# A change to a kernel

A Trainium2 kernel in raw Bass. Each change is traced through the code before it is run; then its result is given, and at the end why.

## The inputs

From the reference program:

~~~python
D_MODEL = 1024
BATCH = 1
SEQ = 256
DEPTH = 2
N_MIXERS = 2
N_ATTN_LAYERS = (DEPTH + 1) // 2
N_SSM_LAYERS = DEPTH // 2
HEAD_DIM = 64
N_HEADS = D_MODEL // (2 * HEAD_DIM)
Q_BLOCK = 128
REL_BUCKETS = 32
REL_MAX_DIST = 128
GROUP_CH = 16
GROUPS = D_MODEL // GROUP_CH
SSM_STATE = 64
SSM_CHUNK = 128
D_FF = 2816
FFN_RESIDUAL = 0.5
PLE_DIM = 256
N_NORMS = 8
RMS_EPS = 1e-6
NEG_INF = -1e30
DEPTH_2 = 1
N_Q_HEADS = 8
N_KV_HEADS = 2
WINDOW = 128
ATT_BLOCK = 128
N_BUCKETS = 32
MAX_DISTANCE = 128
REC_HEADS = 4
REC_KEY_DIM = 128
REC_VAL_DIM = 128
REC_CHUNK = 64
EPS = 1e-6
ATT_Q_W = N_Q_HEADS * HEAD_DIM
ATT_KV_W = N_KV_HEADS * HEAD_DIM
REC_K_W = REC_HEADS * REC_KEY_DIM
REC_V_W = REC_HEADS * REC_VAL_DIM
IN_W = ATT_Q_W + 2 * ATT_KV_W + 2 * REC_K_W + 2 * REC_V_W + 2 * D_MODEL
_drawn_inputs = setup_inputs
def setup_inputs(seed=0):
    out = dict(first_inputs(seed))
    for name, value in second_inputs(seed + 1).items():
        if name != "x":
            out[name + "_2"] = value
    return out
def setup_inputs(seed=0):
    import zlib
    import numpy as np
    out = dict(_drawn_inputs(seed))
    spreads = {}
    factors = {'ssm_lam_re': 64.0,
     'ssm_b_re': 2.856,
     'ssm_b_im': 2.865,
     'ssm_c_re': 2.846,
     'ssm_c_im': 2.875,
     'ssm_b_glu': 8.0,
     'rel_bias_2': 3.139,
     'norm_ffn1_2': 6.564,
     'norm_mix_2': 4.636,
     'attn_sinks_2': 64.0,
     'rec_norm_2': 34.198,
     'norm_ffn2_2': 6.859,
     'norm_ple_2': 64.0,
     'w_ple_gate_2': 2.921}
    for name, (base, spread) in spreads.items():
        noise = np.random.default_rng([zlib.crc32(name.encode()), seed]).standard_normal(out[name].shape)
        drawn = base * np.exp(spread * noise) if base else spread * noise
        out[name] = __import__('jax').numpy.asarray(drawn.astype(out[name].dtype))
    for name, factor in factors.items():
        out[name] = (out[name] * factor).astype(out[name].dtype)
    return out
~~~

## The kernel

This version passes the check below. Parts that the changes do not touch are left out, as marked.

~~~python
import math
from contextlib import ExitStack
import numpy as np
import concourse.bass as bass
from concourse import mybir
D = 1024
S = 256
FF = 2816
NF = FF // 128
U = 2048
HU = U // 2
NRAW = 2
NSPLIT = 4
# ... lines 14 to 22 left out
ATTN_AT, PLE_AT, GLU_AT, MIX_AT = 66, (164, 322, 518), 240, 398
# ... lines 24 to 31 left out
PLACED, STORED = 5, 12
# ... lines 33 to 37 left out
LINEARS = ("ffn0", "v0", "v2", "v3", "wo", "ffn1", "proj0", "gate0", "ffn2", "glu1", "glu2", "ffn3", "proj1", "gate1", "ffn4",
           "w_out", "ffn5", "proj2", "gate2")
BEFORE = ("", "ffn0", "wo", "ffn1", "gate0", "ffn2", "glu2", "ffn3", "gate1", "ffn4", "w_out", "ffn5", "gate2")
# ... lines 41 to 43 left out
LO, HI = slice(0, 512), slice(512, D)
def up_at(n, j):
    return FFN_AT[n] + (4 + 6 * (j - 1) if j else 0)
def down_at(n, f):
# ... lines 48 to 54 stand in the diff
SCORE_AT = [j + 2 for j in QK_AT]
def up_bank(n, j):
    return (0, 4)[min(j, 1)] if n != 1 else (4, 6)[min(j, 1)]
def turn_bank(n):
# ... lines 59 to 73 left out
def counts(per):
# ... lines 75 to 77 left out
    return lambda k, h, i=None: base[k] + h * per[k] + (per[k] if i is None else i + 1)
N_SQ1 = [2 * (k in POST) for k in range(N_SET)]
n_sq_first = counts([n + 2 for n in N_SQ1])
def n_sq(k, h, i=None):
# ... lines 82 to 84 left out
    i = n + 1 if i is None else i
    return n_sq_first(k, 0, 0) + (h * n + i if i < n else n + 2 * h + i)
n_yg = counts(N_SQ1)
n_x = counts([0] + [2] * 12)
# ... lines 89 to 91 left out
n_tr = counts([1 if k == PLACED else 0 if k == STORED else 2 for k in range(N_SET)])
n_part = counts([2 * (k in GATED) for k in range(N_SET)])
n_ev = counts([0 if k in (PLACED, STORED) else 2 for k in range(N_SET)])
# ... lines 95 to 97 left out
    def wait_ge(self, s, n):
        if self.seen.get(id(s), 0) < n:
            self.seen[id(s)] = n
            self.e.wait_ge(s, n)
class Weave:
# ... lines 103 to 106 left out
    def fill(self, n=1):
        while n and self.tasks:
            t = self.tasks.pop(0)
            if next(t, t) is not t:
# ... lines 111 to 120 left out
class Ahead:
    def __init__(self):
        self.n, self.done = 0, -1
    def upto(self, v):
        while self.n <= min(v + AHEAD, N_HALF - 1) and (self.n < NSPLIT or self.n - NSPLIT <= self.done):
            self.n += 1
            yield self.n - 1
def program(nc, w, rows, cols, pT, b1c, ssm_s, ssm_b, ssm_c, ssm_cc, oh, idn, eo, x, out, scr):
# ... lines 129 to 132 left out
    with ctx:
# ... lines 134 to 138 left out
        whi = sb("whi", [128, NSPLIT, HU], f32r)
        wlo = sb("wlo", [128, NSPLIT, HU], f32r)
        X = sb("X", [128, 2, D])
        xn = sb("xn", [128, 2, D])
# ... lines 143 to 150 left out
        gr = sb("gr", [128, 2, D])
# ... lines 152 to 161 left out
        PS = ctx.enter_context(nc.psum_tensor("PS", [128, 8, 512], f32))
# ... lines 163 to 182 left out
        def groups(kts, head, tail):
            g = [list(range(head))] + [[k] for k in range(head, kts - tail)] + [list(range(kts - tail, kts))]
# ... lines 185 to 199 left out
        s_hi, s_lo, s_used, s_y, s_half = (sem(n) for n in ("s_hi", "s_lo", "s_used", "s_y", "s_half"))
        s_gu, s_silu, s_hm, s_hT, s_hhi, s_hlo = (sem(n) for n in ("s_gu", "s_silu", "s_hm", "s_hT", "s_hhi", "s_hlo"))
        s_sq, s_yg, s_ms, s_r1, s_X, s_r2, s_xn = (sem(n) for n in ("s_sq", "s_yg", "s_ms", "s_r1", "s_X", "s_r2", "s_xn"))
# ... lines 203 to 213 left out
        s_perm, s_u, s_tg, s_in, s_st, s_ys, s_gelu, s_ghi, s_glo, s_z1, s_z2 = (
            sem(n) for n in ("s_perm", "s_u", "s_tg", "s_in", "s_st", "s_ys", "s_gelu", "s_ghi", "s_glo",
# ... lines 216 to 298 left out
        z1 = cut(2 * D).rearrange("p (h n) -> p h n", h=2)
# ... lines 300 to 349 left out
        M_PAIR = MIX_AT + 38
        PROJECTED = ((1, 0), (1, 2), (1, 4), (0, 0), (0, 2), (0, 4), (1, 6), (0, 6))
        M_OUT = MIX_AT + 46
        def m_half(j):
            return MIX_AT + 18 + 2 * (j + (j > 4) + (j > 6) + (j == 4) + (j == 6))
        def take_turns(k, steps, hooks={}):
            at = [0, 0]
            for i, h in enumerate(ORDER_DEFER if k in DEFER else ORDER):
# ... lines 358 to 362 left out
        def parts_of(u):
            n = HU // len(G_COLS[u])
            return [(slice(n * i, n * i + n), c) for i, c in enumerate(G_COLS[u])]
        def y_ready(q, k, h, low=False):
            name = BEFORE[k]
            if low:
                q.wait_ge(s_half, 2 * [n for n in LINEARS if n[0] != "v"].index(name) + h + 1)
            elif h:
                q.wait_ge(s_used, LAST[name] + 1)
            else:
                q.wait_ge(s_y, LINEARS.index(name) + 1)
        def sync(sp):
            q = Waits(sp)
            at = [1]
            def weights(v):
                while at[0] <= min((v + AHEAD - 1) // 2 + NRAW, N_HALF // 2 - 1):
                    u = at[0]
                    at[0] += 1
                    if u >= NRAW:
                        q.wait_ge(s_lo, 2 * (u - NRAW) + 1)
                        q.wait_ge(s_lo0, 2)
                    sp.dma_start(raw[:, u % NRAW, :], w[u]).then_inc(s_raw[u % NRAW], 16)
            def row(i):
                sp.dma_start(gr[:, i % 2, :], rows[i:i + 1, :].to_broadcast([128, D])).then_inc(s_row[i % 2], 16)
            def settle_rows(k):
                if k:
                    weights(LAST[BEFORE[k]] - 1)
# ... lines 390 to 395 left out
            def bias_in(k):
                if k:
                    q.wait_ge(s_X, n_x(8, 1))
                sp.dma_start(b_tab[0:32, 0:b_nh[k]], b_src[k]).then_inc(l_tab[k], 16)
                sp.dma_start(b_oh[0:32, :], oh).then_inc(l_tab[k], 16)
            def bias_out(k):
                weights(up_at(4 * k, 1) + 3)
                q.wait_ge(s_vec, (2, 5)[k])
                sp.dma_start(scr[k, 0:b_nh[k], :], b_vec[0:b_nh[k], :]).then_inc(s_scr, 16)
                weights(up_at(4 * k, 2) + 2)
                q.wait_ge(s_scr, 16 * k + 16)
                for i, (a, o, n) in enumerate(((0, 0, 256), (256, 128, 128))):
                    src = bass.AP(tensor=scr.tensor, offset=scr.offset + k * 16 * 384 + o, ap=[[1, 128], [384, b_nh[k]], [1, n]])
                    sp.dma_start(big[k][:, :, a:a + n], src).then_inc(l_big[k], 16)
            def ple_in(layer):
                q.wait_ge(s_X, n_x((2, 6, 10)[layer], 1))
# ... lines 412 to 416 left out
            weights(-AHEAD - 1)
            weights(0)
# ... lines 419 to 425 left out
            for i, d in enumerate((z_lre, z_lim, z_ldt, dsk)):
# ... lines 427 to 430 left out
            weights(up_at(1, 0))
            for i, d in enumerate(s_b):
# ... lines 433 to 435 left out
            weights(up_at(2, 0))
            q.wait_ge(s_sq, n_sq(4, 1))
            for i, d in enumerate(c0):
                sp.dma_start(d, ssm_c[i]).then_inc(l_bc, 16)
            weights(LAST["ffn2"] - 1)
# ... lines 441 to 447 stand in the diff
            q.wait_ge(s_z2, 4)
            row(ROW_GLU[1] + 2)
            settle_rows(6)
            ple_in(1)
# ... lines 452 to 459 left out
            weights(N_HALF)
            for h in range(2):
                for i, f in enumerate((LO, HI)):
# ... lines 463 to 465 left out
        def gpsimd(g):
# ... lines 467 to 479 left out
            def post_r(k, h):
                if k in POST:
                    if k == PLACED:
# ... lines 483 to 496 left out
            def link(i, done=s_gc):
                if done is s_gc:
# ... lines 499 to 502 left out
            def clear():
                q.wait_ge(s_X, n_x(2, 1))
# ... lines 505 to 564 left out
            q.wait_ge(s_X, n_x(9, 1))
# ... lines 566 to 570 left out
        def scalar(a):
            q = Waits(a)
            bg, ahead = Weave(), Ahead()
            def use(v):
                for u in ahead.upto(v):
                    if u:
                        q.wait_ge(s_raw[u // 2 % NRAW], 16 * (u // 2 // NRAW + 1))
                    else:
                        q.wait_ge(s_first, 16)
                    if u >= NSPLIT:
                        q.wait_ge(s_used, u - NSPLIT + 1)
                    hi, src = whi[:, u % NSPLIT, :], raw[:, u // 2 % NRAW, u % 2 * HU:u % 2 * HU + HU]
                    if u not in G_COLS:
                        a.activation(hi, src, ACT.Copy).then_inc(s_hi, 1)
                        continue
                    q.wait_ge(l_ct, 16)
                    for f, c in parts_of(u):
                        e = a.activation(hi[:, f], src[:, f], ACT.Copy, scale=ct[:, c:c + 1])
                        if u == 0:
                            e.then_inc(s_hi0, 1)
                    if u:
                        e.then_inc(s_hi, 1)
            def half_unit(v, n=1):
                use(v)
                ahead.done = v
                bg.fill(n)
            def linear(name, kts, head=1, tail=1, finish=None, there=None, n_fill=1):
                v0 = LAST[name] - kts + 1
                for ks in groups(kts, head, tail):
                    for k in ks:
                        use(v0 + k)
                        if there:
                            there(k)
                    if finish and ks[0] == 0:
                        finish()
                    ahead.done = v0 + ks[-1]
                    bg.fill(n_fill)
# ... lines 608 to 628 left out
            def load_table(f):
                q.wait_ge(s_mh, 1)
                a.activation(warm, mh[:, 0:1], f)
            def load_sigmoid(k):
                if k == 5:
                    load_table(ACT.Sigmoid)
            def squares2(k, h):
# ... lines 636 to 638 left out
                for i, f in enumerate((LO, HI)):
                    if k:
                        q.wait_ge(s_X, n_x(k, h, i))
# ... lines 642 to 685 left out
            def ffn(n):
                k = 2 * n
                def silu(j, h):
# ... lines 689 to 691 left out
                    if h:
                        q.wait_ge(s_used, up_at(n, j) + 4)
# ... lines 694 to 698 left out
                def hidden_hi(j):
                    J = NJ * n + j
                    q.wait_ge(s_hT, J + 1)
                    if j >= 2:
                        q.wait_ge(s_used, down_at(n, 2 * j - 3) + 1)
# ... lines 704 to 724 left out
                use(down_at(n, NF - 2))
                use(down_at(n, NF - 1))
# ... lines 727 to 730 left out
            def ple(layer):
                k = (3, 7, 11)[layer]
                v0 = LAST[f"proj{layer}"] - 1
                def projected(h):
                    if h:
                        q.wait_ge(s_used, LAST[f"proj{layer}"] + 1)
# ... lines 737 to 745 left out
                use(v0)
# ... lines 747 to 749 left out
                use(v0 + 1)
                projected(1)
                ahead.done = v0 + 1
                linear(f"gate{layer}", 8, head=2, tail=2, finish=rest, there=load_sigmoid)
            def exponential(h):
# ... lines 755 to 759 left out
                for m in range(2):
                    for c, (l, z) in enumerate(RNG):
# ... lines 762 to 778 left out
            def query_key(h):
                b = 4 + h % 2
                q.wait_ge(s_used, ATTN_AT + QK_AT[h] + 2)
                a.activation(turned(q_t[:, h, :]), in128(PS[:, b, 0:S]), ACT.Copy, scale=0.125)
                a.activation(k_t[:, h, :], PS[:, b, S:2 * S], ACT.Copy).then_inc(s_qk, 1)
            def values(name, bank, cols, out):
                for h in range(2):
                    if h:
                        q.wait_ge(s_used, LAST[name] + 1)
# ... lines 788 to 790 left out
            def attention():
# ... lines 792 to 802 left out
                linear("v0", 4, head=4, tail=0, finish=lambda: evict_hi(1, 1))
                use(ATTN_AT + 4)
                values("v0", 0, slice(0, 512), slice(0, 512))
                for j in range(4, 30):
                    if j == 18:
                        values("v2", 2, slice(0, 256), slice(512, 768))
                    if j == 24:
                        values("v3", 2, slice(256, 512), slice(768, 1024))
                    heads(j)
                    half_unit(ATTN_AT + j)
# ... lines 813 to 815 left out
                for j in (30, 31):
                    use(ATTN_AT + j)
                ahead.done = ATTN_AT + 31
# ... lines 819 to 862 left out
            def s5():
                use(GLU_AT)
                for m in range(2):
                    q.wait_ge(s_sc, 2 * m)
                    q.wait_ge(s_rho, 1)
                    r = rho[:, 16 * m:16 * m + 16][:, :, None]
                    if m == 0:
# ... lines 870 to 875 stand in the diff
                        q.wait_ge(s_ys, 2 * m + g + 1)
                        d = gelu[m][:, 512 * g:512 * g + 512].rearrange("p (v q c) -> p q v c", v=T, q=4)
                        y = PS[:, 4 * m + g, :].rearrange("p (q v c) -> p q v c", v=T, q=4)
                        a.activation(d, y, ACT.Gelu_apprx_tanh).then_inc(s_gelu, 1)
                    for g in range(2):
                        q.wait_ge(s_tg, 2 * m + g + 1)
# ... lines 882 to 889 stand in the diff
                    half_unit(v0[0])
                    half_unit(v0[0] + 1)
                    v0[0] += 2
                    return v0[0]
# ... lines 894 to 955 left out
                def sliding():
                    for j in range(4):
# ... lines 958 to 965 left out
                        for i in range(2):
                            for c, (l, z) in enumerate(RNG):
# ... lines 968 to 986 left out
                for j in range(2):
                    q.wait_ge(s_used, pair())
                    a.activation(fq[:, 2 * j:2 * j + 2, :], two(pair_bank(n)), ACT.Sigmoid).then_inc(m_sf, 1)
                    n += 1
                for j in range(2):
                    q.wait_ge(s_used, pair())
# ... lines 993 to 996 left out
                for j in range(2):
                    q.wait_ge(s_used, pair())
# ... lines 999 to 1001 left out
                q.wait_ge(s_used, v0[0] + 1)
# ... lines 1003 to 1005 left out
                q.wait_ge(s_used, v0[0] + 2)
# ... lines 1007 to 1013 left out
                q.wait_ge(s_used, v0[0])
# ... lines 1015 to 1017 left out
                for j in range(8):
                    while j < 2 and "d" not in done:
                        bg.fill()
                    if j in (4, 6):
                        q.wait_ge(s_used, pair())
# ... lines 1023 to 1027 left out
                    q.wait_ge(s_used, pair())
# ... lines 1029 to 1046 left out
                q.wait_ge(s_used, v0[0])
# ... lines 1048 to 1080 left out
        def vector(v):
# ... lines 1082 to 1084 left out
            def use(u0):
                for u in ahead.upto(u0):
                    if u:
                        q.wait_ge(s_hi, u)
                    hi = whi[:, u % NSPLIT, :]
                    src = raw[:, u // 2 % NRAW, u % 2 * HU:u % 2 * HU + HU]
                    lo = wlo[:, u % NSPLIT, :]
                    if u not in G_COLS:
                        v.tensor_tensor(lo, src, hi.bitcast(f32), SUB).then_inc(s_lo, 1)
                        continue
                    q.wait_ge(l_ct, 16)
                    for n, (f, c) in enumerate(parts_of(u)):
                        if u == 0:
                            q.wait_ge(s_hi0, n + 1)
                        e = v.scalar_tensor_tensor(lo[:, f], src[:, f], ct[:, c:c + 1], hi[:, f].bitcast(f32), MUL, SUB)
                        if u == 0:
                            e.then_inc(s_lo0, 1)
                    if u:
                        e.then_inc(s_lo, 1)
# ... lines 1104 to 1107 left out
            def linear(name, kts, head=1, tail=1, finish=None, there=None, n_fill=1):
                v0 = LAST[name] - kts + 1
                for ks in groups(kts, head, tail):
                    for k in ks:
                        use(v0 + k)
                        if there:
                            there(k)
                    if finish and ks[0] == 0:
                        finish()
                    ahead.done = v0 + ks[-1]
                    bg.fill(n_fill)
# ... lines 1119 to 1154 left out
            def add_x(k, h):
# ... lines 1156 to 1159 left out
                else:
                    q.wait_ge(s_X, n_x(k - 1, h))
# ... lines 1162 to 1167 left out
                for i, f in enumerate((LO, HI)):
# ... lines 1169 to 1172 left out
                    v.scalar_tensor_tensor(X[:, h, f], src[:, f], by, X[:, h, f], MUL, ADD).then_inc(s_X, 1)
# ... lines 1174 to 1326 left out
            def head_lo(h):
                hi, lo = o_place[h]
                q.wait_ge(a_oh, h + 1)
                v.tensor_tensor(lo, PS[:, o_bank(h), 0:S], hi.bitcast(f32), SUB).then_inc(a_ol, 1)
            def attention():
# ... lines 1332 to 1342 left out
                linear("v0", 4, head=4, tail=0, finish=lambda: evict_lo(1, 1))
                for j in range(4, 30):
                    heads(j)
                    half_unit(ATTN_AT + j)
# ... lines 1347 to 1357 left out
                for j in (30, 31):
                    use(ATTN_AT + j)
                ahead.done = ATTN_AT + 31
# ... lines 1361 to 1478 left out
            def s5():
                q.wait_ge(s_rot, 1)
                def low(m):
                    for g in range(2):
# ... lines 1483 to 1489 stand in the diff
                    xi = PS[:, 4 * m:4 * m + 4, :].rearrange("p b (i k n) -> p (b i) k n", i=4, k=2)[:, :, :, 0:NCH - 1]
                    co, si = (rot[:, c, i16, :][:, :, None, :].to_broadcast([128, 16, 2, NCH]) for c in range(2))
                    link(v.memset(t[:, :, :, 0:1], 0.0))
                    for z, n, zb in ((0, 4, None), (4, 4, 0), (8, 4, 8), (12, 4, 12)) if m == 0 else ((0, 8, 0), (8, 8, 8)):
# ... lines 1494 to 1497 left out
                        if zb is not None:
                            link(v.tensor_tensor(b[:, zb:z + n, :, f], xi[:, zb:z + n], si[:, zb:z + n, :, f], MUL), s_xr)
                    after_own()
                    q.wait_ge(s_xr, (3, 5)[m])
                    link(v.tensor_tensor(t[:, :, 0, f], t[:, :, 0, f], b[:, :, 1, f], ADD))
# ... lines 1503 to 1508 stand in the diff
                        flat_ = [a.rearrange("p i n -> p (i n)") for a in (turn_b[m][:, k], decay, chunk[m][:, k])]
                        v.tensor_tensor_scan(*flat_, 0.0, MUL, ADD).then_inc(s_sc, 1)
                    q.wait_ge(s_sc, 2 * m + 2)
# ... lines 1512 to 1517 left out
                    for z in (slice(0, 8), slice(8, 16)):
                        link(v.tensor_tensor(t[:, z], b[:, z], co[:, z], MUL))
                        after_own()
                        link(v.tensor_tensor(b[:, z], b[:, z], si[:, z], MUL))
# ... lines 1522 to 1528 stand in the diff
                        q.wait_ge(s_used, LAST["glu1"] + 1)
# ... lines 1530 to 1536 stand in the diff
                        y_ready(q, 6, h, i == 0)
                        v.tensor_tensor(xn[:, h, f], PS[:, 4 * h + i, :], g[:, f], ADD).then_inc(s_z2, 1)
            def mixers():
                v0, done = [MIX_AT], set()
# ... lines 1541 to 1662 left out
                def sliding():
                    for j in range(4):
# ... lines 1665 to 1673 left out
                        for c, (l, z) in enumerate(RNG):
# ... lines 1675 to 1689 left out
                        for c, (l, z) in enumerate(RNG):
# ... lines 1691 to 1750 left out
                for i in range(8):
# ... lines 1752 to 1759 left out
                    for j in () if m else (j0, j0 + 1):
                        q.wait_ge(s_used, v0[0])
# ... lines 1762 to 1769 left out
                linear("w_out", 8, tail=2)
# ... lines 1771 to 1808 left out
        def tensor(pe):
            q = Waits(pe)
            bg = Weave()
            def mm(o, l, r, start, stop):
                return pe.matmul(o, l, r, start=start, stop=stop)
            def mm_add(o, l, r):
                return pe.matmul(o, l, r, start=False, stop=True, skip_group_check=True)
            def weight(u):
                if u:
                    q.wait_ge(s_lo, u)
                else:
                    q.wait_ge(s_lo0, 2)
                return whi[:, u % NSPLIT, :], wlo[:, u % NSPLIT, :]
            def run(parts, base, last, by_half=None, finish=None, step=2, between=None):
                for h in range(2):
                    if between and h:
                        between()
                    if last:
                        for c in range(2):
                            for u, ahi, alo, first, end in parts:
                                hi, lo = weight(u)
                                l_hi, l_lo = ahi[:, 128 * h:128 * h + 128], alo[:, 128 * h:128 * h + 128]
                                for i, (l, r) in enumerate(((l_hi, hi), (l_hi, lo), (l_lo, hi))):
                                    e = mm(PS[:, base + step * h + c, :], l, r[:, 512 * c:512 * c + 512], first and i == 0, end and i == 2)
                                if h and c:
                                    e.then_inc(s_used, 1)
                                elif end:
                                    e.then_inc((s_y if c else s_half), 1)
                        continue
                    if by_half is not None:
                        q.wait_ge(s_xhi, n_ev(by_half, h, 0))
                        if h:
                            q.wait_ge(s_xlo, n_ev(by_half, h, 0))
                    for low in (False, True) if by_half is not None and not h else (None,):
                        if low:
                            if finish:
                                finish()
                            q.wait_ge(s_xlo, n_ev(by_half, h, 0))
                        for u, ahi, alo, first, end in parts:
                            hi, lo = weight(u)
                            l_hi, l_lo = ahi[:, 128 * h:128 * h + 128], alo[:, 128 * h:128 * h + 128]
                            for i, (l, r) in enumerate(((l_hi, hi), (l_hi, lo), (l_lo, hi))):
                                if low is None or low == (i == 2):
                                    for c in range(2):
                                        e = mm(PS[:, base + step * h + c, :], l, r[:, 512 * c:512 * c + 512], first and i == 0, end and i == 2)
                            if low is False:
                                continue
                            if h:
                                e.then_inc(s_used, 1)
            def linear(name, acts, base=0, head=1, tail=1, by_half=None, finish=None, ready=None, n_fill=1, step=2, between=None, after=None):
                kts = len(acts)
                v0 = LAST[name] - kts + 1
                for ks in groups(kts, head, tail):
                    parts = []
                    for k in ks:
                        if len(ks) == 1:
                            weight(v0 + k)
                        parts.append((v0 + k, *acts[k], k == 0, k == kts - 1))
                        if ready:
                            ready(k)
                    first = by_half is not None and ks[0] == 0
                    run(parts, base, ks[-1] == kts - 1, by_half if first else None, finish if first else None, step, None if ks[0] else between)
                    if first:
                        q.wait_ge(s_xlo, n_ev(by_half, 1))
                    bg.fill(n_fill)
                    if after:
                        after(ks[-1])
            def half_unit(u, o):
                hi, lo = (a.rearrange("p (k n) -> p k n", k=8) for a in weight(u))
                for k in range(8):
                    mm(o, hi[:, k, :], xhi[:, k, :], k == 0, False)
                    mm(o, hi[:, k, :], xlo[:, k, :], False, False)
                    e = mm(o, lo[:, k, :], xhi[:, k, :], False, k == 7)
                e.then_inc(s_used, 1)
            def first_half_unit(u, o, settled):
                hi, lo = (a.rearrange("p (k n) -> p k n", k=8) for a in weight(u))
                for k in range(8):
                    q.wait_ge(s_xhi, n_ev(settled, 1, k // 4))
                    mm(o, hi[:, k, :], xhi[:, k, :], k == 0, False)
                    mm(o, lo[:, k, :], xhi[:, k, :], False, False)
                for k in range(8):
                    q.wait_ge(s_xlo, n_ev(settled, 1, k // 4))
                    e = mm(o, hi[:, k, :], xlo[:, k, :], False, k == 7)
                e.then_inc(s_used, 1)
            x_acts = [(xhi[:, k, :], xlo[:, k, :]) for k in range(8)]
            p_acts = [(phi[:, k, :], plo[:, k, :]) for k in range(2)]
            def fill_in(b, u, n):
                hi, _ = weight(u)
                for _ in range(n):
                    mm(PS[:, b, :], hi[:, 0:128], hi[:, 0:512], True, True)
            def turn_idle(k, b, s, n, products=4):
                q.wait_ge(s, n)
                fill_in(b, LAST[BEFORE[k]] + 1, products)
            def meanwhile(k, h):
                b = tr_bank(k, h, 0)
                if h and k not in DEFER:
                    if k == PLACED:
                        return
                    fill_in(b, LAST[BEFORE[k]] + 1, 4)
                    return
# ... lines 1909 to 1917 stand in the diff
                q.wait_ge(l_id, 16)
                if k not in FOLDED and not (h and k in DEFER):
                    meanwhile(k, h)
                if k == PLACED:
# ... lines 1922 to 1932 left out
                for kq in range(2):
                    if k == 0:
                        q.wait_ge(l_x[h], 16)
                    elif k in FOLDED:
                        q.wait_ge(s_X, n_x(k, h, kq))
# ... lines 1938 to 1948 left out
            def start(n):
                k = 2 * n
                if k in GATED:
                    b = tr_bank(k, 0, 0)
                    q.wait_ge(s_gate, n_part(k, 0, 1))
                    turn_idle(k, b, s_sq, n_sq(k, 0, 1), 3)
                    turn_idle(k, b, s_r1, n_r1(k, 0), 3)
                transposed(k, 0)
            def ffn(n):
                k = 2 * n
                def up(j):
                    v0, b = up_at(n, j), up_bank(n, j)
                    for tiles in tiles_of(n, j):
                        pairs = [tiles[i:i + 2] for i in range(0, len(tiles), 2)]
                        for h in range(2):
# ... lines 1964 to 1968 left out
                            if n == 0 and j == 0 and h == 0 and tiles == (0,):
                                hi, lo = (a[:, 0, :].rearrange("p (k n) -> p k n", k=2) for a in (whi, wlo))
                                q.wait_ge(s_xlo, n_ev(k, 0, 0))
                                for z in range(2):
                                    q.wait_ge(s_hi0, z + 1)
                                    mm(o, xhi[:, z, 0:128], hi[:, z, :], z == 0, False)
                                    mm(o, xlo[:, z, 0:128], hi[:, z, :], False, False)
                                for z in range(2):
                                    q.wait_ge(s_lo0, z + 1)
                                    mm(o, xhi[:, z, 0:128], lo[:, z, :], False, False)
                                continue
                            for pair in pairs:
                                for low in (False, True):
                                    for i in pair:
                                        if j == 0 and h == 0 and tiles == (0, 1) and i == 1 and not low:
                                            transposed(k, 1)
                                        if j == 0:
                                            q.wait_ge(s_xlo if low else s_xhi, n_ev(k, h, i // 2))
                                        hi, lo = (a.rearrange("p (k n) -> p k n", k=2) for a in weight(v0 + i))
                                        for z in range(2):
                                            kt = 2 * i + z
                                            l_hi, l_lo = (a[:, kt, 128 * h:128 * h + 128] for a in (xhi, xlo))
                                            if low:
                                                e = mm(o, l_lo, hi[:, z, :], False, kt == 7)
                                            else:
                                                mm(o, l_hi, hi[:, z, :], kt == 0, False)
                                                mm(o, l_hi, lo[:, z, :], False, False)
                                        if low and h:
                                            e.then_inc(s_used, 1)
                                            bg.fill()
                                        elif low and i == 3:
# ... lines 2000 to 2012 left out
                def part(f):
                    q.wait_ge(s_hlo, NJ * n + f // 2 + 1)
                    return down_at(n, f), hhi[:, f % 4, :], hlo[:, f % 4, :], f == 0, f == NF - 1
                up(0)
                for j in range(1, NJ):
                    up(j)
                    for f in (2 * j - 2, 2 * j - 1):
                        weight(down_at(n, f))
                        run([part(f)], 0, False)
# ... lines 2022 to 2024 left out
                run([part(NF - 2), part(NF - 1)], 0, True)
            def ple(layer):
                k = (3, 7, 11)[layer]
                v0 = LAST[f"proj{layer}"] - 1
                q.wait_ge(s_plo, layer + 1)
                for i in range(2):
                    if i:
                        transposed(k, 0)
                    hi, lo = weight(v0 + i)
                    for h in range(2):
                        l_hi, l_lo = (a[:, 128 * h:128 * h + 128] for a in p_acts[i])
                        for c in range(2):
                            f = slice(512 * c, 512 * c + 512)
                            for z, (l, r) in enumerate(((l_hi, hi), (l_hi, lo), (l_lo, hi))):
                                e = mm(PS[:, 4 + 2 * h + c, :], l, r[:, f], i == 0 and z == 0, i == 1 and z == 2)
                            if h and c:
                                e.then_inc(s_used, 1)
# ... lines 2042 to 2044 left out
                linear(f"gate{layer}", x_acts, 4, head=2, tail=2, by_half=k, finish=lambda: transposed(k, 1),
# ... lines 2046 to 2083 left out
            def attention():
                def values(name, cols, bank, ns, last, by_half=None):
                    w_n = cols.stop - cols.start
                    per = HU // w_n
                    for h in range(2):
                        for low, n in [(b, n) for b in (False, True) for n in ns] if by_half is not None and not h else [(None, n) for n in ns]:
                            if low is not True and by_half is not None:
                                q.wait_ge(s_xhi, n_ev(by_half, h, n // 2))
                            if low is not False and by_half is not None:
                                q.wait_ge(s_xlo, n_ev(by_half, h, n // 2))
                            if low is False and h == 0 and n == 2:
                                transposed(1, 1)
                            u = LAST[name] - 8 // per + 1 + n
                            hi, lo = (a.rearrange("p (k n) -> p k n", k=per) for a in weight(u))
                            for k in range(per):
                                kt = per * n + k
                                l_hi, l_lo = (a[:, 128 * h:128 * h + 128] for a in x_acts[kt])
                                for i, (l, r) in enumerate(((l_hi, hi), (l_hi, lo), (l_lo, hi))):
                                    if low is None or low == (i == 2):
                                        e = mm(PS[:, bank + h, cols], l, r[:, k, :], kt + i == 0, kt == 7 and i == 2)
                            if low is False:
                                continue
                            if h:
                                e.then_inc(s_used, 1)
# ... lines 2108 to 2119 left out
                for h in range(8):
                    if h == 6:
                        for n in range(2):
                            values("v2", slice(0, 256), 2, (n,), n == 1)
# ... lines 2124 to 2127 left out
                    for n in range(2):
                        half_unit(ATTN_AT + QK_AT[h] + n, PS[:, b, S * n:S * n + S])
                        heads(QK_AT[h] + n)
                for n in range(2):
                    values("v3", slice(256, 512), 2, (n,), n == 1)
                    heads(22 + n)
                q.wait_ge(s_qk, 8)
                linear("wo", o_place, 4, tail=2, step=-2, ready=lambda k: q.wait_ge(a_ol, k + 1),
                       between=lambda: q.wait_ge(s_vv, 6), after=lambda k: heads(24 + k))
# ... lines 2137 to 2168 left out
            def s5():
                for n in (1, 2):
                    q.wait_ge(s_u, n)
                    fill_in(0, GLU_AT, 3)
# ... lines 2173 to 2193 left out
                def from_states(m, half=None):
                    whole, turned_ = chunk[m], turn_b[m]
                    if m == 0:
                        terms = ((1, 0, whole[:, 0]), (1, 1, whole[:, 1]), (2, 1, turned_[:, 0]), (3, 0, turned_[:, 1]))
                    else:
                        terms = ((4 + 2 * half, 0, whole[:, 0]), (5 + 2 * half, 1, whole[:, 1]))
                    for ready, k, state in terms:
                        q.wait_ge(s_st, ready)
                        for i in range(8 * half, 8 * half + 8) if m else range(16):
                            e = mm_add(yb(m, i), state[:, i, :], cst[:, k, 16 * m + i, :, :].rearrange("p v n -> p (v n)"))
                            if i % 8 == 7 and ready == terms[-1][0]:
                                e.then_inc(s_ys, 1)
                def gelu_turned(m, g):
                    q.wait_ge(s_gelu, 2 * m + g + 1)
# ... lines 2208 to 2226 stand in the diff
                    n -= 2
                    if n >= 0:
                        s, c = ((m_sf, n + 1) if n < 2 else (m_q, n - 1) if n < 4 else (m_aq, n - 3) if n < 6 else
                                (m_ak, 1) if n == 6 else (m_av, 1) if n == 7 else None) if n < 8 else (
# ... lines 2231 to 2395 left out
                hi, lo = weight(u0[0] + 1)
                for h in range(2):
                    o = PS[:, 4 + nb[0] % 2, 128 * h:128 * h + 128]
                    for k in range(8):
                        f = slice(128 * k, 128 * k + 128)
                        l_hi, l_lo = (z[:, k, 128 * h:128 * h + 128] for z in (xhi, xlo))
                        mm(o, l_hi, hi[:, f], k == 0, False)
                        mm(o, l_hi, lo[:, f], False, False)
                        e = mm(o, l_lo, hi[:, f], False, k == 7)
                e.then_inc(s_used, 1)
# ... lines 2406 to 2408 left out
                for c in range(4):
                    hi, lo = weight(u0[0])
                    u0[0] += 1
                    for k in range(2):
                        kt = 2 * c + k
                        f = slice(512 * k, 512 * k + 512)
                        for h in range(2):
                            l_hi, l_lo = (z[:, kt, 128 * h:128 * h + 128] for z in (xhi, xlo))
                            mm(PS[:, h, :], l_hi, hi[:, f], kt == 0, False)
                            mm(PS[:, h, :], l_hi, lo[:, f], False, False)
                            e = mm(PS[:, h, :], l_lo, hi[:, f], False, kt == 7)
                    e.then_inc(s_used, 1)
# ... lines 2421 to 2435 left out
                def projected(i, ks):
                    m, j0 = PROJECTED[i]
                    hi, lo = (z.rearrange("p (j k n) -> p j k n", j=2, k=4) for z in weight(u0[0] + i))
                    for j in (j0, j0 + 1):
# ... lines 2440 to 2442 left out
                        for k in ks:
                            ahi, alo = r_place[k] if m else (hhi[:, k, :], hlo[:, k, :])
                            mm(o, hi[:, j - j0, k, :], ahi, k == 0, False)
                            mm(o, hi[:, j - j0, k, :], alo, False, False)
                            e = mm(o, lo[:, j - j0, k, :], ahi, False, k == 3)
                    if 3 in ks:
                        e.then_inc(s_used, 1)
                for n, ks in enumerate(((0, 1), (2, 3))):
# ... lines 2451 to 2461 left out
                linear("w_out", m_place, 0, tail=2, ready=lambda k: q.wait_ge(m_plo, k + 1))
# ... lines 2463 to 2501 left out
def pack(i):
# ... lines 2503 to 2505 left out
    def rows_(m, n=1024):
        per = U // n
        k = m.reshape(-1, per, 128, n)
        for j in range(k.shape[0]):
            units.append(k[j].transpose(1, 0, 2).reshape(128, U))
    def ffn(w_in, w_out):
        down = w_out.reshape(NF // 2, 256, D)
        for j in range(NF // 2):
            rows_(np.concatenate([w_in[:, 256 * j:256 * j + 256], w_in[:, FF + 256 * j:FF + 256 * j + 256]], 1), 512)
            if j:
                rows_(down[j - 1])
        rows_(down[NF // 2 - 1])
    for l in range(2):
        ffn(i["ffn_w_in"][l, 0], i["ffn_w_out"][l, 0])
        if l == 0:
            qkv = i["attn_w_qkv"][0]
            rows_(qkv[:, 2048:2560], 512)
            for h in range(8):
                if h == 6:
                    rows_(qkv[:, 2560:2816], 256)
                ws(qkv[:, 128 * h:128 * h + 128], qkv[:, D + 128 * h:D + 128 * h + 128])
            rows_(qkv[:, 2816:3072], 256)
# ... lines 2528 to 2535 stand in the diff
    ffn(i["w_ffn1_in_2"][0], i["w_ffn1_out_2"][0])
    w = i["w_in_2"][0]
    aq, ak, av, rq, rf, ri, rg, ga, gb = np.split(w, np.cumsum([512, 128, 128, 512, 512, 512, 512, 1024]), axis=1)
# ... lines 2539 to 2546 left out
    rows_(ri, 512)
# ... lines 2548 to 2551 left out
    wa = i["w_att_proj_2"][0].reshape(8, 64, D)
# ... lines 2553 to 2558 left out
    rows_(i["w_out_2"][0])
    ffn(i["w_ffn2_in_2"][0], i["w_ffn2_out_2"][0])
    rows_(i["w_ple_proj_2"][0])
    rows_(i["w_ple_gate_2"][0])
# ... lines 2563 to 2569 left out
def layout(i):
# ... lines 2571 to 2573 left out
    rows = [g[0, j] for j in (1, 2, 3, 5, 7)] + [g[1, 1], g[1, 2], i["ssm_b_glu"][0, :D], i["ssm_b_glu"][0, D:]]
# ... lines 2575 to 2582 left out
    for n, m in enumerate(folded):
# ... lines 2584 to 2614 left out
def kernel(**inputs):
# ... lines 2616 to 2620 left out
    out = nc.dram_tensor("out_0", (1, S, D), mybir.dt.float32, kind="ExternalOutput").ap()
# ... lines 2622 to 2626 left out
~~~

## The check

Each version is built for the chip and then run in the instruction-level simulator with its race detector on. The run must end, and the outputs must be finite and agree with the reference within bounds. A version can fail by a data race, a semaphore race, a deadlock, NaN or inf, wrong values, a read of memory that it has not written, or a refusal by the build. The simulator fills memory that was never written with NaN and refuses most reads of bytes that still belong to an earlier tile.

## Change 1, to the kernel above

~~~diff
--- before.py
+++ after.py
@@ -48,7 +48,7 @@
     j = f // 2
     return FFN_AT[n] + (8 + 6 * j if j < NJ - 1 else 64) + f % 2
 LAST = {f"ffn{n}": down_at(n, NF - 1) for n in range(6)}
-LAST.update(v0=ATTN_AT + 3, v2=ATTN_AT + 17, v3=ATTN_AT + 23, wo=ATTN_AT + 31, glu1=GLU_AT + 7, glu2=GLU_AT + 15, w_out=MIX_AT + 53)
+LAST.update(v0=ATTN_AT + 3, v2=ATTN_AT + 17, v3=ATTN_AT + 23, wo=ATTN_AT + 31, glu1=GLU_AT + 11, glu2=GLU_AT + 15, w_out=MIX_AT + 53)
 LAST.update({f"proj{i}": PLE_AT[i] + 1 for i in range(3)})
 LAST.update({f"gate{i}": PLE_AT[i] + 9 for i in range(3)})
 QK_AT = [(4 if h < 6 else 6) + 2 * h for h in range(8)]
@@ -441,7 +441,7 @@
             q.wait_ge(s_ys, 2)
             for i in ROW_GLU:
                 row(i)
-            weights(LAST["glu1"])
+            weights(LAST["glu1"] - 4)
             q.wait_ge(s_z1, 2)
             row(ROW_GLU[0] + 2)
             weights(LAST["glu2"] - 1)
@@ -870,6 +870,7 @@
                         q.wait_ge(s_sq, n_sq(PLACED, 1))
                         a.activation(decay[:, :, 0:1], r, ACT.Copy, scale=0.0)
                     a.activation(decay[:, :, 1:NCH], r.to_broadcast([128, 16, NCH - 1]), ACT.Copy).then_inc(s_dec, 1)
+                load_table(ACT.Gelu_apprx_tanh)
                 def gelu_high(m):
                     q.wait_ge(s_in, 8)
                     for g in range(2):
@@ -882,8 +883,8 @@
                         y = PS[:, 4 * m + g, :].rearrange("p (v e n) -> p v e n", v=T, e=2)
                         a.activation(in_time(xhi, m, g), y, ACT.Copy).then_inc(s_ghi, 1)
                 gelu_high(0)
-                linear("glu1", 8, there=lambda k: gelu_high(1) if k == 4 else None)
-                linear("glu2", 8, tail=2, there=load_sigmoid)
+                linear("glu1", 12, there=lambda k: gelu_high(1) if k == 4 else None)
+                linear("glu2", 4, tail=2, there=lambda k: load_sigmoid(k + 4))
             def mixers():
                 v0, done = [MIX_AT], set()
                 def pair():
@@ -1483,7 +1484,6 @@
                         q.wait_ge(s_ghi, 2 * m + g + 1)
                         y = PS[:, 4 * m + g, :].rearrange("p (v e n) -> p v e n", v=T, e=2)
                         v.tensor_tensor(in_time(xlo, m, g), y, in_time(xhi, m, g).bitcast(f32), SUB).then_inc(s_glo, 1)
-                use(GLU_AT)
                 for m in range(2):
                     t, b = (a.rearrange("p k i n -> p i k n") for a in (chunk[m], turn_b[m]))
                     f, i16 = slice(1, NCH), slice(16 * m, 16 * m + 16)
@@ -1503,6 +1503,7 @@
                     link(v.tensor_tensor(t[:, :, 1, f], t[:, :, 1, f], b[:, :, 0, f], SUB))
                     if m:
                         low(0)
+                        use(GLU_AT)
                     after_own()
                     q.wait_ge(s_dec, m + 1)
                     for k in range(2):
@@ -1522,7 +1523,7 @@
                         after_own()
                         v.tensor_tensor(t[:, z, 0, :], t[:, z, 0, :], b[:, z, 1, :], SUB).then_inc(s_st, 1)
                         v.tensor_tensor(t[:, z, 1, :], t[:, z, 1, :], b[:, z, 0, :], ADD).then_inc(s_st, 1)
-                linear("glu1", 8, there=lambda k: low(1) if k == 4 else None)
+                linear("glu1", 12, there=lambda k: low(1) if k == 4 else None)
                 g = row_in(ROW_GLU[0])
                 for h in range(2):
                     if h:
@@ -1530,7 +1531,7 @@
                     else:
                         q.wait_ge(s_y, LINEARS.index("glu1") + 1)
                     v.tensor_tensor(z1[:, h, :], flat(4 * h + 2), g, ADD).then_inc(s_z1, 1)
-                linear("glu2", 8, tail=2)
+                linear("glu2", 4, tail=2)
                 g = row_in(ROW_GLU[1])
                 for h in range(2):
                     for i, f in enumerate((LO, HI)):
@@ -1909,9 +1910,9 @@
                 if k in POST:
                     turn_idle(k, b, s_sq, n_sq(k, h, 0))
                     turn_idle(k, b, s_r1, n_r1(k, h))
-                turn_idle(k, b, s_X, n_x(k, h, 1))
+                turn_idle(k, b, s_X, n_x(k, h, 1), 9 if k == PLACED else 4)
                 if k not in DEFER:
-                    turn_idle(k, b, s_X, n_x(k, 1, 1))
+                    turn_idle(k, b, s_X, n_x(k, 1, 1), 8 if k == PLACED else 4)
             def transposed(k, h):
                 if k == STORED:
                     return
@@ -2208,19 +2209,48 @@
                     for n in range(T):
                         e = pe.transpose(PS[:, 4 * m + g, 128 * n:128 * n + 128], gelu[m][:, 512 * g + 128 * n:512 * g + 128 * n + 128], idt[:, :])
                     e.then_inc(s_tg, 1)
-                def second(k):
-                    if k == 3:
-                        for g in range(2):
-                            from_states(1, g)
-                        for g in range(2):
-                            gelu_turned(1, g)
+                u1 = [GLU_AT + k + k // 4 * 4 for k in range(8)]
+                u2 = [GLU_AT + 4 + k + k // 4 * 4 for k in range(8)]
+                def part(u, k):
+                    return u[k], *x_acts[k], k == 0, k == 7
+                def second_half(k, h, low):
+                    u, (ahi, alo) = u2[k], x_acts[k]
+                    q.wait_ge(s_hi, u)
+                    hi, lo = whi[:, u % NSPLIT, :], wlo[:, u % NSPLIT, :]
+                    if low is not False:
+                        weight(u)
+                    l_hi, l_lo = ahi[:, 128 * h:128 * h + 128], alo[:, 128 * h:128 * h + 128]
+                    for i, (l, r) in enumerate(((l_hi, hi), (l_lo, hi), (l_hi, lo))):
+                        if low is None or low == (i == 2):
+                            for c in range(2):
+                                e = mm(PS[:, 4 * h + c, :], l, r[:, 512 * c:512 * c + 512], k == 0 and i == 0, False)
+                    return e
                 own(0)
+                fill_in(2, GLU_AT, 5)
                 from_states(0)
                 for g in range(2):
                     gelu_turned(0, g)
                 own(1)
-                linear("glu1", x_acts, 2, step=4, ready=lambda k: q.wait_ge(s_glo, k // 2 + 1), after=second)
-                linear("glu2", x_acts, 0, tail=2, step=4)
+                for k in range(4):
+                    q.wait_ge(s_glo, k // 2 + 1)
+                    run([part(u1, k)], 2, False, step=4)
+                for k in range(2):
+                    second_half(k, 0, False)
+                for g in range(2):
+                    from_states(1, g)
+                for g in range(2):
+                    second_half(2 + g, 0, False)
+                    gelu_turned(1, g)
+                for k in range(4):
+                    second_half(k, 0, True)
+                q.wait_ge(s_glo, 4)
+                for k in range(4):
+                    second_half(k, 1, None).then_inc(s_used, 1)
+                for k in range(4, 8):
+                    run([part(u1, k)], 2, k == 7, step=4)
+                for k in (4, 5):
+                    run([part(u2, k)], 0, False, step=4)
+                run([part(u2, 6), part(u2, 7)], 0, True, step=4)
             def mixers():
                 u0, done, nb = [MIX_AT], set(), [0]
                 def bank_free(n):
@@ -2528,8 +2558,9 @@
             rows_(i["attn_w_o"][0])
         else:
             glu = i["ssm_w_glu"][0].reshape(4, 4, 2, 32, 2 * D).transpose(0, 2, 1, 3, 4).reshape(D, 2 * D)
-            rows_(glu[:, 0:D])
-            rows_(glu[:, D:])
+            for j in range(2):
+                rows_(glu[512 * j:512 * j + 512, 0:D])
+                rows_(glu[512 * j:512 * j + 512, D:])
         ffn(i["ffn_w_in"][l, 1], i["ffn_w_out"][l, 1])
         rows_(i["ple_w_proj"][l])
         rows_(i["ple_w_gate"][l])
~~~

### Trace

1. The hunks, in order:
- LAST["glu1"] goes from GLU_AT+7 to GLU_AT+11 (GLU_AT = 240, so 247 to 251); glu2 stays 255.
- sync: `weights(LAST["glu1"] - 4)`, still weights(247), before the wait on s_z1.
- scalar: a Gelu table warm-up; glu1 runs over 12 half units, glu2 over 4, with gelu_high(1) still at k == 4.
- vector: `use(GLU_AT)` moves behind low(0) in m = 1; linears of 12 and 4, low(1) at k == 4.
- tensor: turn_idle product counts for PLACED; s5 reordered with second_half (PSUM banks 0, 1, 4, 5), a fill_in on bank 2, and waits on s_hi and s_glo.
- pack: GLU weights interleaved in blocks of 512 rows.

2. Does the packing match the indices? rows_ with n = 1024 puts two k tiles in a unit of 2048, so 512 rows give two units, or four half units. The order is glu1 k 0-3 (240-243), glu2 k 0-3 (244-247), glu1 k 4-7 (248-251), glu2 k 4-7 (252-255). u1[k] = 240 + k + k//4*4 gives 240..243, 248..251; u2 gives 244..247, 252..255. It matches.

3. Does s_used keep unit order? The u1 runs increment for 240-243. second_half with h = 1 increments for 244-247, after the h = 0 products. Then come 248-251 and 252-255. On k == 7 `run(..., last)` gives s_half and s_y for h = 0, and s_used at h = 1, c = 1. z1's wait for h = 1 is 252, the count after unit 251. This closes.

4. PSUM banks and accumulation. glu1 uses 2 + 4h + c: 2, 3, 6, 7. glu2 uses 4h + c: 0, 1, 4, 5. Banks 0 and 1 held gelu_turned(0) output, read by gelu_high(0) and low(0); the first second_half(0, 0, False) follows a wait for s_glo 2. Banks 4 and 5 get from_states(1) and gelu_turned(1) first; second_half(k, 1, None) starts after `q.wait_ge(s_glo, 4)`, after low(1)'s reads. The start flag is set at k == 0, i == 0 only, once for each bank; the low pass for h = 0 adds (l_hi, lo) once. The sums are complete.

5. Is xhi or xlo read too early? Tiles k 0-3 come from m = 0 and are guarded by s_glo 1 and 2. Tiles 4-7 are guarded by s_glo 4. second_half with low False reads whi alone, and s_hi equals u once unit u is split, because unit 0 raises no s_hi. That is guarded too.

6. `fill_in(2, GLU_AT, 5)` after own(0): weight(240) waits for s_lo 240. That unit was split in ffn2's tail, since use(239) with done = 237 reaches 240 for any AHEAD of 1 or more. Bank 2 belongs to xi of m = 0; the wait inside own(0) that would cover its reads is left out, so this stays open.

7. Vector's moved `use(GLU_AT)`: own and from_states need no unit beyond 240, and low(0) waits only for s_ghi 2, from work of m = 0. Units 241-243 are split afterwards. Tensor's run of u1[2] waits for s_lo 242 and vector reaches that with only tensor work issued before that run. No cycle here.

8. Scalar's gelu_high(1) at k == 4. It blocks on s_tg 4, which gelu_turned(1, 1) raises after second_half(3, 0, False), which waits for s_hi 247. Has scalar split 247 by then? Its use(244) has done = 243, so it splits up to min(244 + AHEAD, 247). The value of AHEAD is on a left-out line. With AHEAD = 3 or more unit 247 is split; its s_used wait is 244, met by u1[3]. With AHEAD = 2 it stops at 246: tensor waits for s_hi 247 while scalar waits for s_tg 4, a cycle.

9. Raw loads before z1. sync runs weights(247), then `q.wait_ge(s_z1, 2)`. It issues pairs up to (247 + AHEAD - 1)//2 + 2. With AHEAD = 3 that is 249//2 + 2 = 126, units 252 and 253. Does anything before z1 need unit 254? The last trip of linear("glu1", 12) on vector is k = 11: use(251) with done = 250. The loop condition admits n = 254, since 254 <= 251 + 3 and 254 - 4 = 250 <= 250. So vector waits for s_hi 254. Scalar, also in use(251), waits for s_raw of pair 127 before splitting 254. Pair 127 is issued only by `weights(LAST["glu2"] - 1)`, after the s_z1 wait, and both s_z1 increments follow vector's linear. The cycle is sync to s_z1, vector to s_hi 254, scalar to s_raw 127, sync.

10. Did the old code have this cycle? There glu1's last trip was use(247), reaching 250 at most, inside pair 125, which weights(247) issued. Keeping 247 while the linear runs to 251 is what opens the gap.

11. Other values of AHEAD. With 2, step 9 closes (use(251) reaches 253, and pair 126 is issued) but step 8 hangs. With 4 or more, step 8 closes, and weights(247) gives 250//2 + 2 = 127, so pair 127 is issued after s_lo 251, which vector reaches from use(248). So only AHEAD of 4 or more escapes. NSPLIT = 4 makes a look-ahead of 3 the natural one: with done = v - 1 the slot rule already stops at v + 3, and there a larger AHEAD adds no split. It cannot be fixed from printed lines.

12. Smaller places. load_sigmoid(k + 4) fires at k = 1 of glu2, in the same place as before. load_table waits for s_mh. The larger turn_idle counts only repeat products into a bank already used for filling. y_ready for glu2 uses s_used 256, s_y and s_half by name, unchanged in order.

13. Weighing: packing, banks and semaphore order hold. The load cycle of step 9 for AHEAD = 3, or the split cycle of step 8 for 2 or less, would occur on every schedule; the bank 2 fill is only an open possibility. The forecast is a hang in s5 around glu1's last half unit, tempered by the unprinted constant.

Verdict before the run: it deadlocks (chance of passing: 37 in 100).

### Result

The version deadlocked.

~~~text
DeadlockException: Deadlock detected!
simulate(): machine quiescent with 53 timeline(s) still parked — deadlock:
  core 0 I-11318: parked on SemWait { wait: SyncWait { sync_type: semaphore, id: 127, ant_name: Some("s_lo"), wait_mode: sem_ge_imm, wait_value: Some(254), wait_reg: None }, receive_overhead_ns: 29 }
  core 0 I-11336: 
~~~

## Trying a fix

Step 9 found it. The wait for s_lo 254 is tensor's `weight(254)` for `part(u2, 6)`; vector cannot split unit 254 while pair 127 sits behind sync's wait for s_z1. The second entry is cut. The repair tried here is to issue pair 127 before that wait.

~~~diff
--- before.py
+++ after.py
@@ -442,5 +442,5 @@
             for i in ROW_GLU:
                 row(i)
-            weights(LAST["glu1"] - 4)
+            weights(LAST["glu1"])
             q.wait_ge(s_z1, 2)
             row(ROW_GLU[0] + 2)
~~~

With AHEAD likely 3, `weights(251)` issues pairs through 128. Pair 127 needs s_lo 251 and pair 128 needs s_lo 253; vector's glu1 linear reaches both and splits 254 without s_z1. Rows and their slots stay in order. The deadlock may hide wrong values or a later ordering fault in the longer idle fills and the reordered GLU sums, though banks, packing and s_used counts agree. Chance of passing: 88 in 100.

The patched version passed the check.

The pass confirms that loading pair 127 before the wait for s_z1 cures the hang; the patched version was not run on a chip. The patch asks for one pair more than the hang needs, pair 128, whose wait for s_lo 253 is met within the same linear, and it keeps the rest of the change. AHEAD was inferred, since its line is left out. The longer idle fills and the reordered sums passed together and were not tested alone.

## Why change 1 failed

The rule comes from the code: every load that a linear looks ahead to must be issued before sync waits for that linear's result. Before the change, glu1's last unit was also the argument of sync's `weights` call, so the loads covered the look-ahead. The edit moved `LAST["glu1"]` and cancelled the move with `- 4`. The same semaphores would hang a chip (not run).

The trace in hindsight. The forecast was right, and step 9 decided it. Steps 8, 9 and 11 rested on the left-out AHEAD. The stop at unit 254 fits AHEAD = 3: a value of 2 would have stopped tensor at s_hi 247, and 4 or more would have loaded pair 127. Step 6 leaned on left-out vector lines of ffn2 and left the reads of bank 2 open. Step 7 is slightly off in counting unit 241 among those split after low(0): if `done` is 237 at use(239), as step 6 has it, an AHEAD of 3 admits unit 241 there too. The verdict does not turn on it. The patched version keeps that fill and passes the check, which settles it for the simulator alone.

To carry over. When a change lengthens or regroups a run of weight units, recompute the highest unit each engine's look-ahead touches on the last trip, and compare it with the highest load issued before the loading queue waits for that run's result.
